# A change to a kernel

A Trainium2 kernel in raw Bass. Each change is traced through the code before it is run; then its result is given, and at the end why.

## The inputs

From the reference program:

~~~python
D_MODEL = 1024
BATCH = 1
SEQ = 256
DEPTH = 2
DEC_BATCH = 8
DEC_SEQ = 8
PAST_LEN = 2048
PAGE_SIZE = 128
N_EVEN = (DEPTH + 1) // 2
N_ODD = DEPTH // 2
NORM_EPS = 1e-6
MLA_HEADS = 8
MLA_NOPE = 64
MLA_ROPE = 32
MLA_V = 64
MLA_Q_RANK = 384
MLA_KV_RANK = 256
MLA_LAT = MLA_KV_RANK + MLA_ROPE
MLA_SCALE = (MLA_NOPE + MLA_ROPE) ** -0.5
ROPE_THETA = 10000.0
Q_BLOCK = 128
RWKV_HEADS = 8
RWKV_HEAD = 64
RWKV_DIM = RWKV_HEADS * RWKV_HEAD
RWKV_W_LORA = 64
RWKV_A_LORA = 64
RWKV_G_LORA = 128
RWKV_PROJ = 3 * RWKV_DIM + RWKV_W_LORA + RWKV_A_LORA + RWKV_G_LORA
RWKV_SPLITS = [RWKV_DIM, 2 * RWKV_DIM, 3 * RWKV_DIM, 3 * RWKV_DIM + RWKV_W_LORA, 3 * RWKV_DIM + RWKV_W_LORA + RWKV_A_LORA]
RWKV_LN_EPS = 64e-5
EVEN_IN = MLA_Q_RANK + MLA_LAT + RWKV_PROJ
EVEN_MIX = MLA_HEADS * MLA_V + RWKV_DIM
GLA_HEADS = 4
GLA_DK = 128
GLA_DV = 256
GLA_KDIM = GLA_HEADS * GLA_DK
GLA_VDIM = GLA_HEADS * GLA_DV
GLA_GATE_RANK = 16
GLA_GATE_NORM = 16.0
GLA_CHUNK = 64
D_FF = 2816
~~~

The reference program's inputs, by name, type and shape:

~~~text
x_prompt: float32 [1, 256, 1024]
x_sample: float32 [8, 8, 1024]
cache_mla: float32 [1, 160, 128, 288]
state_rwkv: float32 [1, 8, 8, 64, 64]
state_rwkv_shift: float32 [1, 8, 1792]
state_gla: float32 [1, 8, 4, 128, 256]
page_table: int32 [8, 16]
norm_mix_even: float32 [1, 1024]
norm_ffn_even: float32 [1, 1024]
w_in_even: float32 [1, 1024, 2464]
mla_q_norm: float32 [1, 384]
mla_kv_norm: float32 [1, 256]
mla_w_uq: float32 [1, 384, 768]
mla_w_uk: float32 [1, 256, 8, 64]
mla_w_uv: float32 [1, 256, 8, 64]
rwkv_mu: float32 [1, 1792]
rwkv_w0: float32 [1, 512]
rwkv_w2: float32 [1, 64, 512]
rwkv_a0: float32 [1, 512]
rwkv_a2: float32 [1, 64, 512]
rwkv_g2: float32 [1, 128, 512]
rwkv_k_k: float32 [1, 8, 64]
rwkv_k_a: float32 [1, 8, 64]
rwkv_r_k: float32 [1, 8, 64]
rwkv_ln_g: float32 [1, 8, 64]
rwkv_ln_b: float32 [1, 8, 64]
w_out_even: float32 [1, 1024, 1024]
ffn_w_gu_even: float32 [1, 1024, 5632]
ffn_w_down_even: float32 [1, 2816, 1024]
norm_mix_odd: float32 [1, 1024]
norm_ffn_odd: float32 [1, 1024]
w_in_odd: float32 [1, 1024, 3088]
gla_a2: float32 [1, 16, 512]
gla_ab: float32 [1, 512]
gla_norm: float32 [1, 4, 256]
w_out_odd: float32 [1, 1024, 1024]
moe_router: float32 [1, 1024, 8]
moe_w_gu: float32 [1, 8, 1024, 7168]
moe_w_down: float32 [1, 8, 3584, 1024]
final_norm: float32 [1024]
~~~

## The kernel

This version passes the check below. Parts that the changes do not touch are left out, as marked.

~~~python
from contextlib import ExitStack
import numpy as np
import concourse.bass as bass
from concourse import mybir
F32 = mybir.dt.float32
F32R = mybir.dt.float32r
I32 = mybir.dt.int32
ALU = mybir.AluOpType
ACT = mybir.ActivationFunctionType
AX_X = mybir.AxisListType.X
P = 128
D = 1024
DC = D // P
SEQ, NB, DS = 256, 8, 8
TOK = SEQ + NB * DS
TILES = [(0, P), (P, P), (2 * P, NB * DS)]
PAST, PAGE = 2048, 128
NPAGE = PAST // PAGE
H = 8
NOPE, ROPE, VD = 64, 32, 64
# ... lines 21 to 23 left out
RH, RD = 8, 64
# ... lines 25 to 32 left out
DFF, DFE = 2816, 3584
# ... lines 34 to 49 left out
def constants():
# ... lines 51 to 104 left out
    cols, at, parts = {}, 0, []
    for k, a in f.items():
        a = np.ascontiguousarray(a, dtype=np.float32)
        cols[k] = (at, a.shape[1])
        at += a.shape[1]
        parts.append(a)
    return cols, np.concatenate(parts, 1)
class Signal:
    def __init__(self, sem):
        self.sem, self.n = sem, 0
# ... lines 115 to 119 left out
def model(nc, A, O):
# ... lines 121 to 123 left out
    def sem(name):
        names[0] += 1
        layer_sems.append(nc.alloc_semaphore(f"{name}_{names[0]}"))
        return layer_sems[-1]
# ... lines 128 to 139 left out
    with ctx:
        CC, _ = constants()
        consts = sbuf(ctx, "consts", [P, sum(n for _, n in CC.values())])
        def C(name, rows=P, lo=0, hi=None):
            at, n = CC[name]
            return consts[0:rows, at + lo:at + (n if hi is None else hi)]
# ... lines 146 to 181 left out
        at, r_ = 0, []
        for n in (3 * NE + 3, 192, 192, 3 * NE, 3 * NE, 3 * 8, NE, 24, 24, 24, 24, 8, 4):
            r_.append(hrow[:, at:at + n])
# ... lines 185 to 195 left out
        ps = [ctx.enter_context(nc.psum_tensor(f"bank{b}", [P, 512], F32)) for b in range(8)]
# ... lines 197 to 210 left out
        class Linear:
            def __init__(self, name, tiles, banks):
                self.full, self.act, self.dve = sem(name + "_full"), sem(name + "_act"), sem(name + "_dve")
                self.tiles, self.banks = tiles, banks
                assert len(banks) % 2 == 0
            def pe(self, pe, weights, chunks, rhs, ready=None, rows=None):
                nb = len(self.banks)
                for t in range(self.tiles):
# ... lines 219 to 227 left out
            def out(self, t, rows=P):
                return ps[self.banks[t % len(self.banks)]][0:rows, 0:TOK]
            def run_act(self, s, body):
                for t in range(0, self.tiles, 2):
                    s.wait_ge(self.full, t + 1)
                    body(t).then_inc(self.act, 1)
            def run_dve(self, v, body):
                for t in range(1, self.tiles, 2):
# ... lines 236 to 249 left out
                dv(v, last)
            def pe(t):
                t.wait_ge(sq_ready, 1)
                for k in range(chunks):
                    mm = t.matmul(ps[bank][:, 0:TOK], C("ones"), scratch[:, k, :], start=(k == 0), stop=(k == chunks - 1))
                mm.then_inc(sum_ready, 1)
            def act(s):
                s.wait_ge(var_ready, 1)
                s.activation(rstd[:, :], rstd[:, :], ACT.Sqrt).then_inc(rstd_ready, 1)
            return dve, pe, act
        def product(t, out, w_hi, w_lo, x_hi, x_lo, start, stop):
# ... lines 261 to 266 stand in the diff
                ring = sbuf(st, name + "_ring", [P, NS, DC * 256])
                whi = sbuf(st, name + "_w_hi", [P, NSP, DC * 256], F32R)
                wlo = sbuf(st, name + "_w_lo", [P, NSP, DC * 256], F32R)
                xhi = sbuf(st, name + "_x_hi", [P, DC, TOK], F32R)
                xlo = sbuf(st, name + "_x_lo", [P, DC, TOK], F32R)
                landed = [sem(f"{name}_landed{i}") for i in range(NS)]
                x_split, hi_ready, split, full = (sem(f"{name}_{x}") for x in ("x_split", "hi_ready", "piece_split", "full"))
                taken = {"act": sem(name + "_act"), "dve": sem(name + "_dve")}
                before = [sum(o[4] == outs[n][4] for o in outs[:n]) for n in range(len(outs))]
                def view(buf, slot, i):
                    n = pieces[i][1]
                    return buf[:, slot, 0:DC * n].rearrange("p (c n) -> p c n", c=DC)
# ... lines 279 to 286 left out
                with nc.Block() as block:
# ... lines 288 to 295 left out
                    def _(s):
                        if norm:
                            norm[2](s)
                        for i in range(len(pieces)):
                            if i >= NSP:
                                s.wait_ge(full, sum(o[0] <= i - NSP for o in outs))
                            s.wait_ge(landed[i % NS], 16 * (i // NS + 1))
                            s.activation(view(whi, i % NSP, i), view(ring, i % NS, i), ACT.Copy).then_inc(hi_ready, 1)
# ... lines 304 to 306 left out
                    def _(v):
                        if norm:
                            norm[0](v)
                        for i in range(len(pieces)):
                            if i < 2:
                                part = slice(DC // 2 * i, DC // 2 * (i + 1))
                                dv(v, v.tensor_copy(xhi[:, part, :], src[:, part, :]))
                                v.tensor_tensor(xlo[:, part, :], src[:, part, :], xhi[:, part, :].bitcast(F32), ALU.subtract).then_inc(x_split, 1)
                            v.wait_ge(hi_ready, i + 1)
                            v.tensor_tensor(view(wlo, i % NSP, i), view(ring, i % NS, i), view(whi, i % NSP, i).bitcast(F32), ALU.subtract).then_inc(split, 1)
# ... lines 317 to 319 left out
                    def _(t):
                        if norm:
                            norm[1](t)
                        for n, (piece, at, width, tile, _, _) in enumerate(outs):
# ... lines 324 to 327 left out
                            for k in range(DC):
                                if n == 0 and k % (DC // 2) == 0:
                                    t.wait_ge(x_split, k // (DC // 2) + 1)
                                w_hi, w_lo = (view(b, piece % NSP, piece)[:, k, at:at + width] for b in (whi, wlo))
                                if tile is None:
                                    mm = product(t, shape(n), w_hi, w_lo, xhi[:, k, :], xlo[:, k, :], k == 0, k == DC - 1)
                                else:
                                    toks = slice(TILES[tile][0], TILES[tile][0] + TILES[tile][1])
                                    mm = product(t, shape(n), xhi[:, k, toks], xlo[:, k, toks], w_hi, w_lo, k == 0, k == DC - 1)
# ... lines 337 to 339 left out
        with ExitStack() as ev:
# ... lines 341 to 346 left out
            with ExitStack() as ml:
# ... lines 348 to 357 left out
                with ExitStack() as st:
                    NS, NSP, NBK = 4, 3, 6
# ... lines 360 to 363 left out
                    whi = sbuf(st, "proj_w_hi", [P, NSP, DC * 256], F32R)
                    wlo = sbuf(st, "proj_w_lo", [P, NSP, DC * 256], F32R)
                    xhi = sbuf(st, "proj_x_hi", [P, DC, TOK], F32R)
                    xlo = sbuf(st, "proj_x_lo", [P, DC, TOK], F32R)
# ... lines 368 to 373 left out
                    (turned, x_act, x_dve, vec_full, vec_ready, x_hi, x_split, sq_ready, sum_full, rt_ready, hi_ready, split, full, taken,
                     sq2_ready, sum2_full, rt2_ready) = (sem(f"proj_{x}") for x in (
                         "x_turned", "x_act", "x_dve", "vec_full", "vec_ready", "x_hi", "x_split", "sq_ready", "sum_full", "root_ready", "hi_ready",
# ... lines 377 to 382 left out
                    def piece_view(buf, slot, i):
                        n = pieces[i][1]
                        return buf[:, slot, 0:DC * n].rearrange("p (c n) -> p c n", c=DC)
                    with nc.Block() as block:
# ... lines 387 to 414 left out
                        def _(t):
                            t.wait_ge(ident_in, 16)
                            for g in range(6):
                                i, half = g // 2, g % 2
                                if half == 0:
# ... lines 420 to 423 left out
                                for c in range(4):
                                    mm = t.transpose(ps[g % 4][:, c * P:c * P + r], xtok[i][0:r, (4 * half + c) * P:(4 * half + c + 1) * P],
# ... lines 426 to 429 left out
                            for n, (piece, at, width, _) in enumerate(outs):
# ... lines 431 to 443 left out
                                for k in range(DC):
                                    if n == 0:
                                        t.wait_ge(x_split, k + 1)
                                    w_hi, w_lo = (piece_view(b, piece % NSP, piece)[:, k, at:at + width] for b in (whi, wlo))
# ... lines 448 to 455 left out
                        def _(s):
# ... lines 457 to 461 left out
                            for g in range(0, 6, 2):
                                s.wait_ge(turned, g + 1)
                                i, half = g // 2, g % 2
# ... lines 465 to 467 left out
                            def x_part(k):
                                s.activation(xhi[:, k, :], xT[:, k, :], ACT.Copy, scale=gain[:, k:k + 1]).then_inc(x_hi, 1)
                            def split_hi(i):
                                if i >= NSP:
                                    s.wait_ge(full, sum(o[0] <= i - NSP for o in outs))
                                s.wait_ge(landed[i % NS], 16 * (i // NS + 1))
                                s.activation(piece_view(whi, i % NSP, i), piece_view(ring, i % NS, i), ACT.Copy).then_inc(hi_ready, 1)
# ... lines 475 to 492 left out
                        def _(v):
                            for g in range(1, 6, 2):
                                v.wait_ge(turned, g + 1)
                                i, half = g // 2, g % 2
# ... lines 497 to 502 left out
                            def x_part(k):
                                v.wait_ge(x_hi, k + 1)
                                v.scalar_tensor_tensor(out=xlo[:, k, :], in0=xT[:, k, :], scalar=gain[:, k:k + 1], in1=xhi[:, k, :].bitcast(F32),
                                                       op0=ALU.mult, op1=ALU.subtract).then_inc(x_split, 1)
# ... lines 507 to 548 left out
                def page_rows(pair, quads):
                    rows = {}
# ... lines 551 to 565 left out
                def turn_in(t, out, pair, e):
                    quad, x, part = turn_entry(e)
                    for n in range(4):
                        page = 4 * quad + n
                        cols = slice(n * P, (n + 1) * P)
# ... lines 571 to 576 left out
                def turn_dst(e):
                    quad, x, part = turn_entry(e)
                    cols = slice(quad * 512, (quad + 1) * 512)
# ... lines 580 to 582 left out
                with ExitStack() as qs:
                    qlT = sbuf(qs, "qlT", [P, 2, H, TOK])
                    qpT = sbuf(qs, "qpT", [P, 2, TOK])
                    with ExitStack() as st:
# ... lines 587 to 606 left out
                        with nc.Block() as block:
# ... lines 608 to 630 left out
                            def _(t):
# ... lines 632 to 669 left out
                                def scores(h):
                                    if h >= 3:
                                        t.wait_ge(p_exp, h - 2)
                                    for q0, k1, at in ((0, P, 0), (P, SEQ, P)):
                                        for c in range(3):
                                            rows = slice(ROPE * (h % 4), ROPE * (h % 4) + ROPE)
# ... lines 676 to 826 left out
                with ExitStack() as st:
# ... lines 828 to 847 left out
                    with nc.Block() as block:
                        @block.sync
                        def _(sp):
                            for p in range(1, NPAIR):
                                rows = page_rows(p, (0, 1))
# ... lines 853 to 865 left out
                        def _(t):
# ... lines 867 to 905 left out
                            def values(p, n):
# ... lines 907 to 912 left out
                                for x in range(2):
                                    rows = P if n < NPAGE else 64
# ... lines 915 to 1003 left out
                        def _(s):
# ... lines 1005 to 1010 left out
                            for p in range(NPAIR):
# ... lines 1012 to 1022 left out
                                for x in range(2):
                                    rows = slice(64 * x, 64 * x + 64)
# ... lines 1025 to 1036 left out
            with ExitStack() as rk:
# ... lines 1038 to 1047 left out
                with ExitStack() as st:
# ... lines 1049 to 1079 left out
                    LEVELS = [[2, 4, 8, 16, 32], [2, 4, 8, 16, 32], [2, 4]]
# ... lines 1081 to 1084 left out
                    with nc.Block() as block:
# ... lines 1086 to 1098 left out
                        def _(v):
# ... lines 1100 to 1180 left out
                            for li in range(5):
                                tiles = [i for i in range(3) if li < len(LEVELS[i])]
# ... lines 1183 to 1238 left out
                        def _(t):
# ... lines 1240 to 1264 left out
                            for i, (lo, r) in enumerate(TILES):
                                for c in range(4):
                                    cols = slice(c * P, (c + 1) * P)
# ... lines 1268 to 1317 left out
                            for n in range(5):
# ... lines 1319 to 1321 left out
                                for c in range(4):
                                    cols = slice(c * P, (c + 1) * P)
# ... lines 1324 to 1330 left out
                            for li in range(5):
                                tiles = [i for i in range(3) if li < len(LEVELS[i])]
# ... lines 1333 to 1348 left out
                with ExitStack() as st:
# ... lines 1350 to 1380 left out
                    def _(t):
                        def head(h):
                            return slice(64 * (h % 2), 64 * (h % 2) + 64), h // 2, slice(h * RD, (h + 1) * RD)
                        def transitions(cs):
                            for pr in range(4):
                                for c in cs:
                                    for h in (2 * pr, 2 * pr + 1):
                                        hs, _, cols = head(h)
# ... lines 1389 to 1393 left out
                        def own_terms(cs):
                            for pr in range(4):
                                for c in cs:
                                    for h in (2 * pr, 2 * pr + 1):
                                        hs, _, cols = head(h)
# ... lines 1399 to 1426 left out
                        for i in range(2):
# ... lines 1428 to 1430 left out
                            for h in range(RH):
                                for c in (2 * i, 2 * i + 1):
                                    js, cols = block_of(c), slice(h * RD, (h + 1) * RD)
# ... lines 1434 to 1478 left out
                        for h in range(RH):
                            hs, pr, cols = head(h)
# ... lines 1481 to 1589 left out
        with ExitStack() as od:
            FC, GU, KG, HALF = DFF // P, DFF // 256, DC // 2, 2048
            with ExitStack() as first:
                hid = sbuf(first, "hid", [P, 2, FC, TOK], F32R)
                hhi, hlo = hid[:, 0, :, :], hid[:, 1, :, :]
            flat = sbuf(od, "hid_f32", [P, 2 * FC * TOK])[:, :]
            at, homes = 0, []
            for n in (GH * TOK, GH * TOK, DC * TOK, 3 * GV, 3 * GH * P, GH * TOK, 3 * GK, TOK, 0, GH * (SEQ // GC), GH * NB, 4):
                homes.append(flat[:, at:at + n])
                at += n
            assert at <= 2 * FC * TOK
# ... lines 1601 to 1609 left out
            assert at + GK * 2 <= 2 * FC * TOK
# ... lines 1611 to 1621 left out
            with ExitStack() as st:
                NS, NSP = 4, 3
                whi = sbuf(st, "w_hi", [P, NSP, HALF], F32R)
                wlo = sbuf(st, "w_lo", [P, NSP, HALF], F32R)
                xhi = sbuf(st, "x_hi", [P, DC, TOK], F32R)
                xlo = sbuf(st, "x_lo", [P, DC, TOK], F32R)
                dn = [(half, k, min(4, FC - k)) for half in range(2) for k in range(0, FC, 4)]
# ... lines 1629 to 1631 left out
                GU0, DN0 = 4, 4 + 2 * GU
                ODD0 = DN0 + len(dn)
# ... lines 1634 to 1636 left out
                        (ODD0 + 2, 0, P, None, kT[:, 2, :]), (ODD0 + 2, P, P, None, kT[:, 3, :])]
                outs += [(ODD0 + 3 + k // 2, k % 2 * P, P, None, qT[:, k, :]) for k in range(4)]
                outs += [(V0 + g, 0, 256, i, rowV[0:TILES[i][1], i, g * 256:(g + 1) * 256]) for g in range(4) for i in range(3)]
                outs += [(G0 + k // 2, k % 2 * P, P, None, gS[:, k, :]) for k in range(DC)]
                by_act = [o[3] is not None for o in outs]
                def size(i):
                    if i < DN0:
                        return HALF
                    return dn[i - DN0][2] * 512 if i < ODD0 else DC * odd[i - ODD0][1]
                landings = [2 if GU0 <= i < DN0 else 1 for i in range(PIECES)]
# ... lines 1647 to 1656 stand in the diff
                def consumed(i):
                    if i < GU0:
                        return full, 2 * (i + 1)
                    if i < ODD0:
                        half = 0 if i < DN0 else dn[i - DN0][0]
                        if i >= DN0 and dn[i - DN0][1] + dn[i - DN0][2] == FC:
                            return dn_full, 4 * (half + 1)
                        return used, i - GU0 + 1 - half
                    return full, 8 + sum(o[0] <= i for o in outs)
                def taken(n):
                    return (odd_act, sum(by_act[:n + 1])) if by_act[n] else (odd_dve, n + 1 - sum(by_act[:n + 1]))
# ... lines 1668 to 1674 left out
                with seam:
                    @block.sync
                    def _(sp):
# ... lines 1678 to 1683 left out
                        for i in range(PIECES):
# ... lines 1685 to 1695 left out
                            if i < GU0:
                                sp.dma_start(dst.rearrange("p (c n) -> p c n", c=DC), w_out[:, :, 256 * i:256 * (i + 1)]).then_inc(landed[i % NS], 16)
                            elif i < DN0:
                                g, half = divmod(i - GU0, 2)
                                for a in range(2):
                                    sp.dma_start(dst.rearrange("p (c a n) -> p c a n", c=KG, a=2)[:, :, a, :],
                                                 w_gu[:, KG * half:KG * (half + 1), a, g * 256:(g + 1) * 256]).then_inc(landed[i % NS], 16)
                            elif i < ODD0:
                                half, k, n = dn[i - DN0]
                                sp.dma_start(dst.rearrange("p (c n) -> p c n", c=n), w_dn[:, k:k + n, 512 * half:512 * (half + 1)]).then_inc(landed[i % NS], 16)
# ... lines 1706 to 1708 left out
                            if i == ODD0 + 3:
                                sp.wait_ge(dn_full, 8)
# ... lines 1711 to 1715 left out
                    def _(t):
# ... lines 1717 to 1730 left out
                        def out_tile(m, ks):
                            w_hi, w_lo = (x[:, m // 2 % NSP, :].rearrange("p (c n) -> p c n", c=DC)[:, :, m % 2 * P:(m % 2 + 1) * P] for x in (whi, wlo))
                            for k in ks:
                                t.wait_ge(m_split, 1 if k < 4 else k - 2)
                                mm = product(t, ps[m][:, 0:TOK], w_hi[:, k, :], w_lo[:, k, :], hhi[:, k, :], hlo[:, k, :], k == 0, k == DC - 1)
                            return mm
                        for m in range(6):
# ... lines 1738 to 1740 left out
                            if m >= 4:
                                t.wait_ge(yr_taken, m - 3)
                            out_tile(m, range(4))
                            if m == 1:
                                t.wait_ge(yr_ready, 1)
                                for c in range(4):
                                    t.matmul(ps[4 + c][:, 0:TOK], C("pick")[32 * c:32 * c + 32, :], yr[32 * c:32 * c + 32, :], start=True, stop=True,
                                             tile_position=(32 * c, 0)).then_inc(yr_full, 1)
                        for m in range(6):
                            out_tile(m, range(4, DC)).then_inc(full, 1)
                        t.wait_ge(split, 4)
                        t.wait_ge(yr_taken, 4)
                        for m in range(6, DC):
                            out_tile(m, range(DC)).then_inc(full, 1)
                        for i in range(GU0, DN0):
                            g, half = divmod(i - GU0, 2)
                            t.wait_ge(split, i + 1)
# ... lines 1758 to 1773 stand in the diff
                                t.matmul(ps[7][:, 0:TOK], C("ones"), sq[:, 0, :], start=True, stop=True).then_inc(sum_full, 1)
                        for i in range(DN0, ODD0):
                            half, k0, n = dn[i - DN0]
                            t.wait_ge(split, i + 1)
# ... lines 1778 to 1791 stand in the diff
                            if n == 0 or outs[n - 1][0] != piece:
                                t.wait_ge(split, piece + 1)
                                if piece == V0 + 2:
                                    t.wait_ge(mm_ready, 1)
                                    for i, (lo, r) in enumerate(TILES):
                                        for h in range(GH):
                                            mm = t.matmul(ps[i][0:r, h * P:h * P + r], t3[:, h, lo:lo + r], t1[:, h, lo:lo + r], start=True, stop=True)
                                        mm.then_inc(at_full, 1)
                                if piece == V0 + 3:
                                    t.wait_ge(mm_ready, 2)
                                    for i, (lo, r) in enumerate(TILES):
# ... lines 1803 to 1808 left out
                            if 0 <= wave < 4:
                                pair, quad = divmod(wave, 2)
# ... lines 1811 to 1815 left out
                                for e in range(2):
                                    for q in range(4):
                                        h, js = 2 * pair + e, slice(GC * q, GC * (q + 1))
# ... lines 1819 to 1825 left out
                            w_hi, w_lo = (x[:, piece % NSP, 0:DC * w].rearrange("p (c n) -> p c n", c=DC)[:, :, at:at + width] for x in (whi, wlo))
                            for k in range(DC):
                                if n == 0:
                                    t.wait_ge(x_split, 8 + k + 1)
                                if tile is None:
                                    mm = product(t, bank[0:width, 0:TOK], w_hi[:, k, :], w_lo[:, k, :], xhi[:, k, :], xlo[:, k, :], k == 0, k == DC - 1)
                                else:
                                    lo, r = TILES[tile]
                                    mm = product(t, bank[0:r, 0:width], xhi[:, k, lo:lo + r], xlo[:, k, lo:lo + r], w_hi[:, k, :], w_lo[:, k, :], k == 0, k == DC - 1)
# ... lines 1835 to 1848 left out
                    def _(s):
                        def split_hi(i):
                            if i >= NSP:
                                s.wait_ge(*consumed(i - NSP))
                            s.wait_ge(landed[i % NS], 16 * sum(landings[i % NS:i + 1:NS]))
                            s.activation(whi[:, i % NSP, 0:size(i)], ring[:, i % NS, 0:size(i)], ACT.Copy).then_inc(hi_ready, 1)
                        def x_part(k, gain, base):
                            s.wait_ge(x_added, base + k + 1)
                            s.activation(xhi[:, k, :], xT[:, k, :], ACT.Copy, scale=gain[:, k:k + 1]).then_inc(x_hi, 1)
# ... lines 1858 to 1863 left out
                        s.activation(hhi[:, 0:4, :], mixT[:, 0:4, :], ACT.Copy).then_inc(m_hi, 1)
# ... lines 1865 to 1871 left out
                        for c in range(4, DC):
                            s.wait_ge(mix_ready, 1 + (c - 4) // 2)
                            s.activation(hhi[:, c, :], mixT[:, c, :], ACT.Copy).then_inc(m_hi, 1)
                        for i in range(3, PIECES):
# ... lines 1876 to 1878 left out
                            if i == DN0 + 8:
# ... lines 1880 to 1884 left out
                            if i == 6:
                                s.wait_ge(sum_full, 1)
                                s.activation(rstd[:, :], ps[7][:, 0:TOK], ACT.Sqrt, bias=C("eps"), scale=1.0 / D).then_inc(root_ready, 1)
                            g = (i - 8) // 2
                            if i >= 8 and i % 2 == 0 and g < GU:
                                for j in range(2):
                                    s.wait_ge(gate_ready, 2 * g + j + 1)
                                    s.activation(hT[:, 4 + j, :], hT[:, j, :], ACT.Silu).then_inc(sil_ready, 1)
                                for j in range(2):
                                    s.wait_ge(prod_ready, 2 * g + j + 1)
                                    s.activation(hhi[:, 2 * g + j, :], hT[:, 6 + j, :], ACT.Copy).then_inc(hhi_ready, 1)
# ... lines 1896 to 1898 left out
                            if i == ODD0 + 2:
                                s.wait_ge(sum_full, 2)
                                s.activation(rstd[:, :], ps[0][:, 0:TOK], ACT.Sqrt, bias=C("eps"), scale=1.0 / D).then_inc(root_ready, 1)
# ... lines 1902 to 1925 left out
                    def _(v):
                        def split_lo(i):
                            v.wait_ge(hi_ready, i + 1)
                            v.tensor_tensor(wlo[:, i % NSP, 0:size(i)], ring[:, i % NS, 0:size(i)], whi[:, i % NSP, 0:size(i)].bitcast(F32),
# ... lines 1930 to 1932 left out
                        def x_part(k, gain, base):
                            v.wait_ge(x_hi, base + k + 1)
                            v.scalar_tensor_tensor(out=xlo[:, k, :], in0=xT[:, k, :], scalar=gain[:, k:k + 1], in1=xhi[:, k, :].bitcast(F32),
                                                   op0=ALU.mult, op1=ALU.subtract).then_inc(x_split, 1)
# ... lines 1937 to 1945 left out
                        def chain(wave):
                            pair, quad = divmod(wave, 2)
# ... lines 1948 to 1961 left out
                        v.tensor_tensor(hlo[:, 0:4, :], mixT[:, 0:4, :], hhi[:, 0:4, :].bitcast(F32), ALU.subtract).then_inc(m_split, 1)
                        split_lo(0)
                        v.wait_ge(yroot_ready, 1)
                        v.reciprocal(yr, yr).then_inc(yr_ready, 1)
                        split_lo(1)
                        for c in (0, 2):
                            for d in range(c, c + 2):
                                v.wait_ge(yr_full, d + 1)
                                v.scalar_tensor_tensor(out=yc[:, d, :], in0=yc[:, d, :], scalar=V("rwkv_ln_g", d), in1=ps[4 + d][:, 0:TOK],
                                                       op0=ALU.mult, op1=ALU.mult).then_inc(yr_taken, 1)
                            v.wait_ge(yr_taken, c + 2)
                            dv(v, v.tensor_tensor(yc[:, c:c + 2, :], yc[:, c:c + 2, :], bonus_b[:, c:c + 2, :], ALU.add))
                            v.tensor_tensor(y[:, c:c + 2, :], yc[:, c:c + 2, :], gT[:, c:c + 2, :], ALU.mult).then_inc(mix_ready, 1)
                            if c == 0:
                                split_lo(2)
                        for c in range(4, DC):
                            v.wait_ge(m_hi, c - 2)
                            v.tensor_tensor(hlo[:, c, :], mixT[:, c, :], hhi[:, c, :].bitcast(F32), ALU.subtract).then_inc(m_split, 1)
                        for i in range(3, PIECES):
# ... lines 1981 to 1992 left out
                            if gated:
                                b = 4 * (g % 2)
                                v.wait_ge(used, 2 * (g + 1))
                                for j in range(2):
                                    v.tensor_tensor(hT[:, j, :], ps[b + 2 * j][:, 0:TOK], rstd[:, :], ALU.mult).then_inc(gate_ready, 1)
                                for j in range(2):
                                    v.tensor_tensor(hT[:, 2 + j, :], ps[b + 2 * j + 1][:, 0:TOK], rstd[:, :], ALU.mult).then_inc(gu_free, 1)
                            if i == DN0 + 8:
                                for m in range(4):
                                    v.wait_ge(dn_full, m + 1)
# ... lines 2003 to 2006 left out
                            if i == ODD0 + 3:
                                v.wait_ge(root_ready, 2)
# ... lines 2009 to 2016 left out
                            if i == 6:
                                v.wait_ge(root_ready, 1)
                                dv(v, v.reciprocal(rstd[:, :], rstd[:, :]))
                            if gated:
                                v.wait_ge(gu_free, 2 * (g + 1))
                                for j in range(2):
                                    v.wait_ge(sil_ready, 2 * g + j + 1)
                                    v.tensor_tensor(hT[:, 6 + j, :], hT[:, 4 + j, :], hT[:, 2 + j, :], ALU.mult).then_inc(prod_ready, 1)
                                for j in range(2):
                                    n = 2 * g + j
                                    v.wait_ge(hhi_ready, n + 1)
                                    v.tensor_tensor(hlo[:, n, :], hT[:, 6 + j, :], hhi[:, n, :].bitcast(F32), ALU.subtract).then_inc(hid_ready, 1)
                            if i == ODD0:
                                for m in range(4, DC):
                                    v.wait_ge(dn_full, m + 1)
# ... lines 2032 to 2087 left out
            used, jobs_ready = sem("pieces_used"), sem("jobs_ready")
# ... lines 2089 to 2102 left out
            (sel_ready, gate_ready, xg_full, x_ready, list_full, list_copied, list_ready, sil_ready, h_ready, hid_ready, y_ready) = (
                sem(f"moe_{x}") for x in ("sel_ready", "gate_ready", "gathered", "x_ready", "list_full", "list_copied", "list_ready", "silu_ready",
# ... lines 2105 to 2124 left out
            with ExitStack() as st:
                NS, NSP = 4, 3
                ring2 = sbuf(st, "out_ring", [P, NS, DC * P])
                whi = sbuf(st, "out_w_hi", [P, NSP, DC * P], F32R)
                wlo = sbuf(st, "out_w_lo", [P, NSP, DC * P], F32R)
# ... lines 2130 to 2164 left out
                with nc.Block() as block:
                    @block.sync
                    def _(sp):
# ... lines 2168 to 2179 left out
                        sp.wait_ge(mix_ready, 6)
# ... lines 2181 to 2199 left out
                        def load_job(e, j, base, first_piece):
                            gu, dn = expert_weights(e)
                            for i in range(first_piece, M_PIECES):
# ... lines 2203 to 2208 left out
                                sp.wait_ge(used, M_PIECES * j + (M_PIECES * base + i + 1 + wrap))
# ... lines 2210 to 2261 left out
                    def _(t):
# ... lines 2263 to 2320 left out
                        for m in range(DC):
# ... lines 2322 to 2324 left out
                            for k in range(DC):
                                if m == 0 and k % 4 == 0:
                                    t.wait_ge(m_split, 5 + k // 4)
                                w_hi, w_lo = (x[:, m % NSP, k * P:(k + 1) * P] for x in (whi, wlo))
# ... lines 2329 to 2347 left out
                        def rows(n):
# ... lines 2349 to 2366 left out
                        t.sem_inc(used, NSM)
# ... lines 2368 to 2386 left out
                        def job(j, base):
# ... lines 2388 to 2405 left out
                            def landed_piece(i):
                                t.wait_ge(m_landed[slot(i)], 16 * (USES[i % NSM] * j + STATIC * M_PIECES // NSM + i // NSM + 1) if looped
                                          else 16 * ((M_PIECES * j + i) // NSM + 1))
                            def slot(i):
                                return i % NSM if looped else (M_PIECES * j + i) % NSM
                            for i in range(FIRST_DN):
                                g, a, k = piece_of(i)
                                landed_piece(i)
                                if g == 1 and k == 0:
                                    t.wait_ge(sil_ready if a == 0 else h_ready, count(2, 1))
                                mm = products(x_in, [3 * a, 3 * a + 1, 3 * a + 2], k, 0, slot(i), 0, quarter(g), k == 0, k == DC - 1,
                                              before=(lambda s_: first(a, g, k, s_)))
                                mm.then_inc(used, 1)
# ... lines 2419 to 2423 left out
                                if i in (7, 8, 9) and not again:
                                    if i == 7:
                                        t.wait_ge(gate_ready, 1)
# ... lines 2427 to 2435 left out
                            t.wait_ge(sil_ready, count(2, 2))
                            t.wait_ge(list_ready, count(1, 2))
                            for d in range(FT // 2):
                                i = FIRST_DN + d
                                landed_piece(i)
                                if d in (0, DC):
                                    t.wait_ge(hid_ready, count(2, d // DC + 1))
                                for q in range(2):
                                    mm = products(m_h, DB, 2 * d + q, 0, slot(i), q * D, D // 4, d == 0 and q == 0, d == FT // 2 - 1 and q == 1)
                                mm.then_inc(used, 1)
# ... lines 2446 to 2452 left out
                    def _(s):
                        def split_hi(i):
                            if i >= NSP:
                                s.wait_ge(full, i - NSP + 1)
                            s.wait_ge(landed[i % NS], 16 * (i // NS + 1))
                            s.activation(whi[:, i % NSP, :], ring2[:, i % NS, :], ACT.Copy).then_inc(hi_ready, 1)
                        def mix_hi(n):
                            s.wait_ge(mix_ready, n + 1)
# ... lines 2461 to 2473 left out
                        s.activation(root[:, 0:8], ssq[:, 0:8], ACT.Sqrt, bias=C("eps"), scale=1.0 / DV).then_inc(root_ready, 1)
# ... lines 2475 to 2483 left out
                        s.activation(root[:, 8:10], ssq[:, 8:10], ACT.Sqrt, bias=C("eps"), scale=1.0 / DV).then_inc(root_ready, 1)
# ... lines 2485 to 2793 left out
~~~

## The check

Each version is built for the chip and then run in the instruction-level simulator with its race detector on. The run must end, and the outputs must be finite and agree with the reference within bounds. A version can fail by a data race, a semaphore race, a deadlock, NaN or inf, wrong values, a read of memory that it has not written, or a refusal by the build. The simulator fills memory that was never written with NaN and refuses most reads of bytes that still belong to an earlier tile.

## Change 1, to the kernel above

~~~diff
--- before.py
+++ after.py
@@ -261,6 +261,13 @@
             t.matmul(out, w_hi, x_hi, start=start, stop=False)
             t.matmul(out, w_hi, x_lo, start=False, stop=False)
             return t.matmul(out, w_lo, x_hi, start=False, stop=stop)
+        def two_halves(t, lower, upper, start, stop):
+            for p in range(3):
+                made = []
+                for rows, (out, w_hi, w_lo, x_hi, x_lo) in ((slice(0, 64), lower), (slice(64, P), upper)):
+                    w, x = (w_hi, w_hi, w_lo)[p], (x_hi, x_lo, x_hi)[p]
+                    made.append(t.matmul(out, w[rows], x[rows], start=start and p == 0, stop=stop and p == 2))
+            return made
         def projection(name, w_dram, pieces, outs, src, norm=None):
             NS, NSP, NBK = 4, 3, 8
             with ExitStack() as st:
@@ -1647,10 +1654,10 @@
                 landed = [sem(f"landed{n}") for n in range(NS)]
                 (hi_ready, split, full, used, dn_full, odd_act, odd_dve, x_added, x_hi, x_split, sq_ready, sum_full, root_ready,
                  m_hi, m_split, mean_full, ysq_ready, var_full, yroot_ready, yr_ready, yr_full, yr_taken, mix_ready,
-                 gate_ready, gu_free, sil_ready, prod_ready, hhi_ready, hid_ready) = (sem(x) for x in (
+                 gate_ready, gu_free, sil_ready, prod_ready, hhi_ready, hid_ready, slot_full, down_slot) = (sem(x) for x in (
                      "hi_ready", "piece_split", "tile_full", "piece_used", "down_full", "odd_taken_act", "odd_taken_dve", "x_added", "x_hi", "x_split",
                      "sq_ready", "sum_full", "root_ready", "mix_hi", "mix_split", "mean_full", "ysq_ready", "var_full", "yroot_ready",
-                     "yr_ready", "yr_full", "yr_taken", "mix_ready", "gate_ready", "gate_up_free", "sil_ready", "prod_ready", "hid_hi", "hid_ready"))
+                     "yr_ready", "yr_full", "yr_taken", "mix_ready", "gate_ready", "gate_up_free", "sil_ready", "prod_ready", "hid_hi", "hid_ready", "gate_up_slot_full", "down_slot_full"))
                 ga_in, z_full, ab_ready, ln_ready, ex_in, ex_out, mm_ready, at_full, at_free, row_full, row_free, u_full, u_taken, rc_full = (sem(x) for x in (
                     "ga_in", "z_full", "absz_ready", "ln_ready", "gexp_in", "gexp_out", "gops_ready", "at_full", "at_free",
                     "grow_full", "grow_free", "update_full", "update_taken", "rstd_col_full"))
@@ -1758,16 +1765,25 @@
                             if half == 0 and g >= 2:
                                 t.wait_ge(gu_free, 2 * (g - 1))
                             w_hi, w_lo = (x[:, i % NSP, :].rearrange("p (c a n) -> p c a n", c=KG, a=2) for x in (whi, wlo))
-                            for j in range(2):
-                                for a in range(2):
-                                    if g == 1 and half == 0 and j == a == 1:
-                                        t.wait_ge(root_ready, 1)
-                                    for q in range(KG):
-                                        k = KG * half + q
-                                        if g == 0:
-                                            t.wait_ge(x_split, k + 1)
-                                        mm = product(t, ps[4 * (g % 2) + 2 * j + a][:, 0:TOK], w_hi[:, q, a, j * P:(j + 1) * P], w_lo[:, q, a, j * P:(j + 1) * P],
-                                                     xhi[:, k, :], xlo[:, k, :], k == 0, k == DC - 1)
+                            for n in range(4):
+                                if g == 1 and half == 0 and n == 1:
+                                    t.wait_ge(root_ready, 1)
+                                if n == 1 and i > GU0:
+                                    t.wait_ge(used, i - GU0)
+                                elif n != 1 and (n or i > GU0):
+                                    t.wait_ge(slot_full, 3 * (i - GU0) + max(n - 1, 0))
+                                for q in range(KG):
+                                    k = KG * half + q
+                                    if g == 0 and n == 0:
+                                        t.wait_ge(x_split, k + 1)
+                                    tiles = []
+                                    for o in (n, (n + 2) % 4):
+                                        j, a = divmod(o, 2)
+                                        cols = slice(j * P, (j + 1) * P)
+                                        tiles.append((ps[4 * (g % 2) + o][:, 0:TOK], w_hi[:, q, a, cols], w_lo[:, q, a, cols], xhi[:, k, :], xlo[:, k, :]))
+                                    _, mm = two_halves(t, *tiles, k == 0 and n < 2, k == DC - 1 and n >= 2)
+                                if n < 3:
+                                    mm.then_inc(slot_full, 1)
                             mm.then_inc(used, 1)
                             if i == GU0:
                                 t.wait_ge(sq_ready, 1)
@@ -1778,14 +1794,23 @@
                             if half == 0:
                                 t.wait_ge(gu_free, 2 * (GU - 1))
                                 t.wait_ge(hid_ready, k0 + n)
-                            for m in range(4):
+                            for slot in range(4):
+                                if slot == 1 and k0:
+                                    t.wait_ge(used, i - GU0 - half)
+                                elif slot > 1 or slot == 0 and k0:
+                                    t.wait_ge(down_slot, 3 * (i - DN0) - half + max(slot - 1, 0))
                                 for q in range(n):
                                     k = k0 + q
-                                    cols = slice(512 * q + P * m, 512 * q + P * (m + 1))
-                                    mm = product(t, ps[4 * (1 - half) + m][:, 0:TOK], whi[:, i % NSP, cols], wlo[:, i % NSP, cols],
-                                                 hhi[:, k, :], hlo[:, k, :], k == 0, k == FC - 1)
-                                if k0 + n == FC:
+                                    tiles = []
+                                    for m in ((1, 3, 0, 2)[slot], (0, 2, 1, 3)[slot]):
+                                        cols = slice(512 * q + P * m, 512 * q + P * (m + 1))
+                                        tiles.append((ps[4 * (1 - half) + m][:, 0:TOK], whi[:, i % NSP, cols], wlo[:, i % NSP, cols], hhi[:, k, :], hlo[:, k, :]))
+                                    lower, mm = two_halves(t, *tiles, k == 0 and slot < 2, k == FC - 1 and slot >= 2)
+                                if slot >= 2 and k0 + n == FC:
+                                    lower.then_inc(dn_full, 1)
                                     mm.then_inc(dn_full, 1)
+                                elif slot < 3:
+                                    mm.then_inc(down_slot, 1)
                             if k0 + n < FC:
                                 mm.then_inc(used, 1)
                         for n, (piece, at, width, tile, _) in enumerate(outs):
~~~

### Trace

**Step 1. Hunks.**
- `two_halves`: a helper issuing three passes. In each, a matmul on partitions 0–63 (`lower`) comes first, then one on 64–127 (`upper`). It returns the last pair.
- Semaphores: `slot_full` and `down_slot` are added to both the target tuple and the name tuple.
- Gate/up loop: four slots over banks `4*(g%2)+o`. The `root_ready` wait moves to n == 1, `x_split` is waited only at n == 0, and there are new waits on `used` and `slot_full`.
- Down loop: four slots over banks `4*(1-half)+m`, with new waits on `used` and `down_slot`, and `dn_full` raised from two matmuls per slot.

**Step 2. Operand legality.** `w[rows]` and `x[rows]` cut partitions from two-dimensional views such as `w_hi[:, q, a, cols]` ([128, 128]) and `xhi[:, k, :]` ([128, 320]). Both operands of a matmul start at 0, or both at 64. The Trainium skill's TensorE page puts the row tile where the operands start and allows 64. No `tile_position` is passed, although the pick matmul passes one; how the builder derives it is not shown. The output is 320 fp32, within one bank. Each product still sums hi·hi, hi·lo and lo·hi over both halves, so the sum is the same apart from order.

**Step 3. Start flags, gate/up.** Slots (lower, upper) are n=0: (0,2); n=1: (1,3); n=2: (2,0); n=3: (3,1). Start is `k == 0 and n < 2` on pass 0, so each of the four banks gets exactly one start, on its first touch (half 0, q=0). Does a second start clear a half-built sum? Slots 2 and 3 never start, and half 1 has k from 4 to 7. Stop falls at k=7 in slots 2 and 3, each bank's last writer.

**Step 4. Row tiles sharing a bank, gate/up.** Different row tiles of one tiling mode must not write one bank × quadrant together. Within a slot the two banks differ. Across slots, bank 0 is lower in slot 0 and upper in slot 2.
- i=4 (GU0): n=0 and n=1 wait for nothing. n=2 waits `slot_full` 1 (slot 0) and n=3 waits 2 (slot 1). The piece ends with 3.
- i=5: n=0 waits 3, covering slot 2 of i=4. n=1 waits `used` 1, raised by slot 3 of i=4. n=2 waits 4, n=3 waits 5.
- i=25, last: n=0 waits 63 = 3·21, n=1 waits `used` 21, n=2 waits 64, n=3 waits 65.

All values are reached by earlier PE instructions, so none can block. Each increment sits on the upper matmul; is the lower one finished by then? The same page states that matmuls end in program order, concurrent row tiles included. Every alternation of row tile is thus covered.

**Step 5. `root_ready`.** Bank 7 holds the variance sum that ACT reads at its i == 6. Under the new order bank 7 is o=3 at g=1, first touched by the upper half of slot 1. The wait at n == 1 precedes it. ACT's Sqrt needs `sum_full` 1, raised after piece GU0, so the earlier position makes no cycle.

**Step 6. `x_split` at g=0.** The old loop finished bank 0 with `x_split` waits up to 4 before touching bank 1. The new loop at n=0, k=0 waits only `x_split` 1 and `split` 5, then starts banks 0 and 2. Bank 2 holds the output projection of chunk 2 until the residual add reads it. Is that read ordered before the start? `x_split` 1 comes from DVE's `x_part(0)`, after ACT's x_hi 1, after `x_added` 1. If DVE issues all residual adds before `x_part(0)`, or before `split_lo(4)`, its FIFO covers bank 2. If adds and splits are interleaved, it might not. The lines issuing these adds (around 1981–1992) are left out. The printed down-projection counterpart walks several m in its own loop, which suggests adds grouped ahead. This stays open as a risk. For the x data itself, slot 0 reaches `x_split` 4 in half 0 and 8 in half 1 before slots 1–3 read the same chunks.

**Step 7. Bank reuse by DVE.** For g ≥ 2, `gu_free` 2(g−1) says that DVE has read all four banks of g−2: `gate_ready` reads come before `gu_free` reads in its queue. DVE starts on `used` 2(g+1), raised by slot 3 of half 1, the piece's last matmul. `consumed` uses the same count for weight slots, which still holds.

**Step 8. Down counts.** FC=22, so each half has six pieces (n = 4,4,4,4,4,2), with DN0=26 and ODD0=38. Lower/upper banks by slot are (1,0), (3,2), (0,1), (2,3). Starts in slots 0 and 1 touch each bank once.
- `used` is 22 at DN0. i=27: slot 1 waits 27−4 = 23, which is piece 26. i=33: 33−4−1 = 28, piece 32, since i=31 raised none. i=37: 32, piece 36.
- `down_slot`: three per piece, two for a last piece (its slot 2 takes the `dn_full` branch). A half gives 17. i=27: slot 0 waits 3, slot 2 waits 4, slot 3 waits 5. i=31: 15, 16, 17. i=32: base 18−1 = 17, slot 2 waits 18, slot 3 waits 19. i=37: base 32, slots 2 and 3 wait 33 and 34, and 34 is the final total.

The subtraction of `half` matches both missing increments.

**Step 9. `dn_full` order.** In the last piece slot 2 finishes m=0 (lower) then m=1 (upper), and slot 3 finishes m=2 then m=3. DVE waits `dn_full, m + 1`, so each count names the right bank, given program-order completion. Upper bank-0 rows were finished in slot 0, which slot 2 waited for. Totals are 4 and 8, matching `consumed` and `sp.wait_ge(dn_full, 8)`.

**Step 10. Banks at k0 == 0.** Half 0 takes banks 4–7, last used by g=9; `gu_free` 20 covers their reads. Half 1 takes banks 0–3, last used by g=10; i=31's `hid_ready` 22 implies those reads are done. No row-tile wait is needed there.

**Step 11. Weighing.** The new slot waits count correctly at first, middle and last trips, including the irregular last down pieces. The riskiest access is the early start of bank 2 at k=0; if it failed, the form would be a data race with the residual add. It rests on DVE issue order, with `x_split` 1 and `split` 5 as the printed guards. No certain fault appears, so a pass is forecast.

Verdict before the run: it passes the check (chance of passing: 71 in 100).

### Result

The version passed the check. It also gave the right result on a Trainium2 chip.

## Why change 1 passed

A near version failed with a data race:

~~~text
PsumBankConflict: PSUM bank conflict (core 0): PE WRITE(bank2) and the earlier PE WRITE(bank2) both use PSUM bank 2, partitions 0-31, and nothing orders them: the earlier instruction is PE instruction #2884 and engine PE is only synchronized with PE instructions through #2788. PSUM collision: two Tensor Engine matmuls from different row tiles (stationary operands at SBUF partitions 64 and 0, tiling mode 64x128) write the same PSUM bank quadrant (partitions 0-127 and 0-127) without ordering. The PE array runs different row tiles of one tiling mode concurrently; on trn2 this is NRT error 1004 (PSUM_COLLISION) at 4 or more fp32 columns per matmul and silently wrong sums at 1-2 columns.
[cut]
~~~

From that version to this one (the hunks that bear on the fault; 2 others are left out):

~~~diff
--- before.py
+++ after.py
@@ -1655,8 +1655,8 @@
                 (hi_ready, split, full, used, dn_full, odd_act, odd_dve, x_added, x_hi, x_split, sq_ready, sum_full, root_ready,
                  m_hi, m_split, mean_full, ysq_ready, var_full, yroot_ready, yr_ready, yr_full, yr_taken, mix_ready,
-                 gate_ready, gu_free, sil_ready, prod_ready, hhi_ready, hid_ready) = (sem(x) for x in (
+                 gate_ready, gu_free, sil_ready, prod_ready, hhi_ready, hid_ready, slot_full, down_slot) = (sem(x) for x in (
                      "hi_ready", "piece_split", "tile_full", "piece_used", "down_full", "odd_taken_act", "odd_taken_dve", "x_added", "x_hi", "x_split",
                      "sq_ready", "sum_full", "root_ready", "mix_hi", "mix_split", "mean_full", "ysq_ready", "var_full", "yroot_ready",
-                     "yr_ready", "yr_full", "yr_taken", "mix_ready", "gate_ready", "gate_up_free", "sil_ready", "prod_ready", "hid_hi", "hid_ready"))
+                     "yr_ready", "yr_full", "yr_taken", "mix_ready", "gate_ready", "gate_up_free", "sil_ready", "prod_ready", "hid_hi", "hid_ready", "gate_up_slot_full", "down_slot_full"))
                 ga_in, z_full, ab_ready, ln_ready, ex_in, ex_out, mm_ready, at_full, at_free, row_full, row_free, u_full, u_taken, rc_full = (sem(x) for x in (
                     "ga_in", "z_full", "absz_ready", "ln_ready", "gexp_in", "gexp_out", "gops_ready", "at_full", "at_free",
@@ -1769,4 +1769,8 @@
                                 if g == 1 and half == 0 and n == 1:
                                     t.wait_ge(root_ready, 1)
+                                if n == 1 and i > GU0:
+                                    t.wait_ge(used, i - GU0)
+                                elif n != 1 and (n or i > GU0):
+                                    t.wait_ge(slot_full, 3 * (i - GU0) + max(n - 1, 0))
                                 for q in range(KG):
                                     k = KG * half + q
@@ -1778,5 +1782,7 @@
                                         cols = slice(j * P, (j + 1) * P)
                                         tiles.append((ps[4 * (g % 2) + o][:, 0:TOK], w_hi[:, q, a, cols], w_lo[:, q, a, cols], xhi[:, k, :], xlo[:, k, :]))
-                                    mm = two_halves(t, *tiles, k == 0 and n < 2, k == DC - 1 and n >= 2)
+                                    _, mm = two_halves(t, *tiles, k == 0 and n < 2, k == DC - 1 and n >= 2)
+                                if n < 3:
+                                    mm.then_inc(slot_full, 1)
                             mm.then_inc(used, 1)
                             if i == GU0:
@@ -1790,4 +1796,8 @@
                                 t.wait_ge(hid_ready, k0 + n)
                             for slot in range(4):
+                                if slot == 1 and k0:
+                                    t.wait_ge(used, i - GU0 - half)
+                                elif slot > 1 or slot == 0 and k0:
+                                    t.wait_ge(down_slot, 3 * (i - DN0) - half + max(slot - 1, 0))
                                 for q in range(n):
                                     k = k0 + q
@@ -1796,8 +1806,10 @@
                                         cols = slice(512 * q + P * m, 512 * q + P * (m + 1))
                                         tiles.append((ps[4 * (1 - half) + m][:, 0:TOK], whi[:, i % NSP, cols], wlo[:, i % NSP, cols], hhi[:, k, :], hlo[:, k, :]))
-                                    lower, mm = two_halves(t, *tiles, k == 0 and slot < 2, k == FC - 1 and slot >= 2, both=True)
-                                if k0 + n == FC and slot >= 2:
+                                    lower, mm = two_halves(t, *tiles, k == 0 and slot < 2, k == FC - 1 and slot >= 2)
+                                if slot >= 2 and k0 + n == FC:
                                     lower.then_inc(dn_full, 1)
                                     mm.then_inc(dn_full, 1)
+                                elif slot < 3:
+                                    mm.then_inc(down_slot, 1)
                             if k0 + n < FC:
                                 mm.then_inc(used, 1)
~~~

The easiest break is a PSUM bank changing row tile. At g=0 bank 2 is `upper` (stationary rows from 64) in slot 0 and `lower` (rows from 0) in slot 2. Both writers sit on the PE queue, and issue order does not order writes from different row tiles of one tiling mode. The PSUM page says software must synchronise them, and the message reports the same rule.

`t.wait_ge(slot_full, 3 * (i - GU0) + max(n - 1, 0))` closes it. For i=4, slot 2 waits for 1, raised by slot 0's last matmul. For i=5, slot 0 waits for 3, raised by slot 2 of i=4. Slots 1 and 3 pair the same way through `used` and `slot_full`. Each increment sits on the slot's last matmul, and matmuls complete in program order.

The near version has the same slots without these waits or `mm.then_inc(slot_full, 1)`. Its message names bank 2 and operands at partitions 64 and 0. That is likely the gate/up loop; the message does not name the loop, and the down loop's half 1 also alternates in bank 2.

The down loop gains matching waits on `used` and `down_slot`. Its counts hold: 17 `down_slot` increments per half, 34 in total, the last wait being for 34.

The trace in hindsight. The forecast was right. Step 4 decided it: it paired the slots sharing a bank and recounted 1, 2, 3 for i=4, then 63, `used` 21, 64 and 65 for i=25. Step 8 did the same for the down loop, including i=33 (`used` 28) and i=37 (32, 33, 34).



Step 6 rested on left-out residual-add lines and on a guess from the down projection. The pass reports no race there, so that doubt is settled for the simulator. Step 11 ranked that early start of bank 2 as riskiest; the near run shows that a row-tile alternation, of the kind closed in steps 4 and 8, was where a fault occurred. Step 2 left the derived tile position open; the build accepted it, and the chip result was right.

To carry over. When full-height matmuls are split into row tiles that take turns on PSUM banks, list each bank's successive writers by row tile and check that every change of tile is ordered after the earlier tile's last matmul, by a wait that covers it or an explicit drain, across piece boundaries and in shorter last pieces too.
